# A change to a kernel

A Trainium2 kernel in raw Bass. Each change is traced through the code before it is run; then its result is given, and at the end why.

## The inputs

From the reference program:

~~~python
D_MODEL = 1024
BATCH = 1
SEQ = 128
DEPTH = 1
DEC_BATCH = 1
DEC_SEQ = 512
PAST_LEN = 128
GRID_W = 64
D_RNN = 1024
RNN_HEADS = 16
RNN_HB = D_RNN // RNN_HEADS
CONV_W = 4
RG_C = 8.0
D_POOL = 512
POOL_WINDOWS = (2, 4, 8, 16)
POOL_GROUPS = 4
POOL_GW = D_POOL // POOL_GROUPS
D_IN = 2 * D_RNN + D_POOL + 2 * D_MODEL
PEER_HEADS = 8
PEER_DKEY = 256
PEER_DHALF = PEER_DKEY // 2
N_KEYS = 128
N_EXPERTS = N_KEYS * N_KEYS
PEER_TOPK = 16
PEER_BLOCK = 128
EPS = 1e-6
POS_BASE = 10000.0
kernel_name = 'hybrid_rglru_pool_peer_flow_step'
_drawn_inputs = setup_inputs
def setup_inputs(seed: int = 0) -> dict:
    key = jax.random.key(seed)
    ks = jax.random.split(key, 32)
    f32 = jnp.float32
    def nrm(k, shape, scale):
        return jax.random.normal(k, shape, f32) * scale
    a8 = jax.random.uniform(ks[14], (DEPTH, 2, D_RNN), f32, 0.9, 0.999)
    sig = a8 ** (1.0 / RG_C)
    rg_lambda = jnp.log(sig) - jnp.log1p(-sig)
    return {
        'x_prompt': nrm(ks[0], (BATCH, SEQ, D_MODEL), 1.0),
        'x_sample': nrm(ks[1], (DEC_BATCH, DEC_SEQ, D_MODEL), 1.0),
        'state_rglru': nrm(ks[2], (DEC_BATCH, DEPTH, 2, D_RNN), 0.5),
        'c': nrm(ks[3], (DEC_BATCH, D_MODEL), 1.0),
        'c_ctx': nrm(ks[4], (D_MODEL,), 1.0),
        'norm1_g': 1.0 + nrm(ks[5], (DEPTH, D_MODEL), 0.02),
        'norm2_g': 1.0 + nrm(ks[6], (DEPTH, D_MODEL), 0.02),
        'w_mod': nrm(ks[7], (DEPTH, D_MODEL, 6 * D_MODEL), D_MODEL ** -0.5),
        'b_mod': nrm(ks[8], (DEPTH, 6 * D_MODEL), 0.01),
        'w_in': nrm(ks[9], (DEPTH, D_MODEL, D_IN), D_MODEL ** -0.5),
        'conv_w': nrm(ks[10], (DEPTH, CONV_W, D_RNN), CONV_W ** -0.5),
        'conv_b': nrm(ks[11], (DEPTH, D_RNN), 0.01),
        'rg_wa': nrm(ks[12], (DEPTH, 2, RNN_HEADS, RNN_HB, RNN_HB), RNN_HB ** -0.5),
        'rg_ba': nrm(ks[13], (DEPTH, 2, D_RNN), 0.01),
        'rg_wx': nrm(ks[15], (DEPTH, 2, RNN_HEADS, RNN_HB, RNN_HB), RNN_HB ** -0.5),
        'rg_bx': nrm(ks[16], (DEPTH, 2, D_RNN), 0.01),
        'rg_lambda': rg_lambda,
        'w_up_rnn': nrm(ks[17], (DEPTH, D_RNN, D_MODEL), D_RNN ** -0.5),
        'pool_w': nrm(ks[18], (DEPTH, POOL_GROUPS, POOL_GW, POOL_GW), POOL_GW ** -0.5),
        'pool_b': nrm(ks[19], (DEPTH, D_POOL), 0.01),
        'pool_scale': 1.0 + nrm(ks[20], (DEPTH, D_POOL), 0.02),
        'w_up_pool': nrm(ks[21], (DEPTH, D_POOL, D_MODEL), D_POOL ** -0.5),
        'w_o': nrm(ks[22], (DEPTH, D_MODEL, D_MODEL), D_MODEL ** -0.5),
        'peer_wq': nrm(ks[23], (DEPTH, D_MODEL, PEER_HEADS * PEER_DKEY), D_MODEL ** -0.5),
        'peer_keys': nrm(ks[24], (DEPTH, PEER_HEADS, 2, N_KEYS, PEER_DHALF), PEER_DHALF ** -0.5),
        'peer_u': nrm(ks[25], (DEPTH, N_EXPERTS, D_MODEL), D_MODEL ** -0.5),
        'peer_v': nrm(ks[26], (DEPTH, N_EXPERTS, D_MODEL), 1.0),
        'final_g': 1.0 + nrm(ks[27], (D_MODEL,), 0.02),
    }
def setup_inputs(seed=0):
    import zlib
    import numpy as np
    out = dict(_drawn_inputs(seed))
    spreads = {}
    factors = {'rg_ba': 32.162,
     'rg_bx': 16.334,
     'pool_b': 4.361,
     'pool_scale': 3.482,
     'final_g': 29.426,
     'conv_b': 2.73}
    for name, (base, spread) in spreads.items():
        noise = np.random.default_rng([zlib.crc32(name.encode()), seed]).standard_normal(out[name].shape)
        drawn = base * np.exp(spread * noise) if base else spread * noise
        out[name] = __import__('jax').numpy.asarray(drawn.astype(out[name].dtype))
    for name, factor in factors.items():
        out[name] = (out[name] * factor).astype(out[name].dtype)
    return out
~~~

## The kernel

This version passes the check below. Parts that the changes do not touch are left out, as marked.

~~~python
import concourse.bass as bass
from concourse import mybir
D = 1024
KC = D // 128
TA, TB = 128, 512
T = TA + TB
HALF = T // 2
NT = T // 128
HEADS, TOPK, NKEY = 8, 16, 128
SLOTS = HEADS * TOPK
EPS = 1e-6
RAW, SPL, SBANKS = 4, 2, 2
GAP = 3
W = TA + GAP + TB + 1
WH = W // 2
PADX = 16
PW = PADX + TA + PADX + TB + PADX
BIG = -3.0e38
# ... lines 19 to 26 stand in the diff
S_H1, S_PB, S_A, S_MG, S_H2, S_END = 0, 8, 12, 20, 28, 36
def hold(eng, sem, value, settled):
    eng.wait_ge(sem, value)
    eng.sem_inc(settled, 1)
class Chain:
    def __init__(self, eng, sem, settled):
        self.eng, self.sem, self.settled, self.total, self.base, self.n, self.looping = eng, sem, settled, 0, 0, 0, False
    def enter(self, i, per):
        if not self.looping:
            self.total, self.looping = self.total + self.n, True
        self.base, self.n, self.per = i * per + self.total, 0, per
    def leave(self, times):
        assert self.n == self.per, (self.n, self.per)
        self.total += times * self.per
# ... lines 41 to 52 left out
def build(nc, xT, posT, cT, vecs_d, iota_d, invc_d, gw_d, pw_d, keys_d, wblk, ublk, u_tab, v_tab, ident_d, iota128_d, gel_d, gate_d, yT, st_out):
    f32, f32r, u32 = mybir.dt.float32, mybir.dt.float32r, mybir.dt.uint32
    ALU, ACT, AX = mybir.AluOpType, mybir.ActivationFunctionType, mybir.AxisListType
    ds = bass.ds
    keep = []
    def sb(name, shape, dt=f32):
        g = nc.sbuf_tensor(name, shape, dt)
        t = g.__enter__()
        keep.append(g)
        return t
    def free_to(mark):
        while len(keep) > mark:
            keep.pop().__exit__(None, None, None)
# ... lines 66 to 68 left out
    raw = sb("raw", [128, RAW, D])
    wHi = sb("wHi", [128, SPL, D], f32r)
# ... lines 71 to 74 left out
    ones = sb("ones", [128, 128])
    iota16 = sb("iota16", [128, 16])
    cvec = sb("cvec", [128, KC * 2])
# ... lines 78 to 87 left out
    wf = sb("wf", [128, 2, TB])
    wfHi = sb("wfHi", [128, 2, TB], f32r)
    wfLo = sb("wfLo", [128, 2, TB], f32r)
    free_to(halves_mark)
    hHi = sb("hHi", [128, KC, T], f32r)
    hLo = sb("hLo", [128, KC, T], f32r)
# ... lines 94 to 97 left out
    sq = sb("sq", [128, 2, T])
# ... lines 99 to 113 left out
    free_to(rec_mark)
# ... lines 115 to 121 left out
    free_to(mix_mark)
    aHi = sb("aHi", [128, KC, T], f32r)
    aLo = sb("aLo", [128, KC, T], f32r)
    gy = sb("gy", [128, 2, T])
    sga = gy
    sgb = sb("sgb", [128, 2, T])
# ... lines 128 to 134 stand in the diff
    sw = sb("sw", [128, 2, NKEY])
    s16 = sb("s16", [128, TOPK])
    c16 = sb("c16", [128, TOPK], u32)
    i1f = sb("i1f", [128, 2, NT * TOPK])
    ab = sb("ab", [128, 2, NT * TOPK], u32)
    abf = sb("abf", [128, 2, NT * TOPK])
    esel = abf
    CI = sb("CI", [128, NT * TOPK], u32)
# ... lines 143 to 162 stand in the diff
             "lo_ready prod_done split_free xpp_ready pooled_ready poolmm_done py_ready sp_e sp_ready "
# ... lines 164 to 170 stand in the diff
    s = {n: sem(n) for n in names}
    raw_ld = [sem(f"raw_ld{j}") for j in range(RAW)]
    raw_used = [sem(f"raw_used{j}") for j in range(RAW)]
    psum_free = [sem(f"psum_free{j}") for j in range(4)]
# ... lines 175 to 178 left out
    def vcol(j, n=1):
        return vecs[:, ds(j, n)]
    NSMALL = 10
    @block.sync
    def _(sp_):
        sp_.dma_start(x[:, :, :], xT).then_inc(s["x_ld"], 16)
        for dst, src in ((hs[:, :, 0:TB], posT), (cvec[:, :], cT), (vecs[:, :], vecs_d), (iota16[:, :], iota_d),
# ... lines 186 to 189 left out
        for j in range(RAW):
            sp_.dma_start(raw[:, j, :], wblk[j, :, :]).then_inc(raw_ld[j], 16)
        with sp_.Fori(1, NB // RAW) as i:
            for j in range(RAW):
                sp_.wait_ge(raw_used[j], i)
                sp_.dma_start(raw[:, j, :], wblk[ds(i * RAW + j, 1), :, :].rearrange("a p n -> (a p) n")
                              ).then_inc(raw_ld[j], 16)
        with sp_.Fori(0, NE // RAW) as i:
            for j in range(RAW):
                sp_.wait_ge(raw_used[j], i + B_U // RAW)
                sp_.dma_start(raw[:, j, :], ublk[ds(i * RAW + j, 1), :, :].rearrange("a p n -> (a p) n")
                              ).then_inc(raw_ld[j], 16)
        def value_group(i):
            for j in range(RAW):
                sp_.wait_ge(raw_used[j], i + B_V // RAW)
                sp_.dma_start(raw[:, j, :], v_tab[ds(i * (RAW * 128) + j * 128, 128), :]).then_inc(raw_ld[j], 16)
            if isinstance(i, int):
                for h in range(2):
                    sp_.wait_ge(gel_st[h], 16 * NE // 2)
                    sp_.wait_ge(gate_st[h], 16 * (NT - 1))
            for j in range(4):
                if not isinstance(i, int):
                    sp_.wait_ge(s["wf_ready"], i * 4 + (j - 3))
                for which, src in enumerate((gate_d, gel_d)):
                    sp_.dma_start(gsr[:, j, which, :], src[ds(i * 4 + j, 1), :, :].rearrange("a p n -> (a p) n")
                                  ).then_inc(gs_ld[j], 16)
        value_group(0)
        with sp_.Fori(1, NE // RAW) as i:
            value_group(i)
        sp_.wait_ge(s["st_ready"], 1)
        sp_.dma_start(st_out, stfin[:, :, :]).then_inc(s["st_st"], 16)
        sp_.wait_ge(s["y_ready"], KC)
        sp_.dma_start(yT, hs[:, :, :]).then_inc(s["y_st"], 16)
        sp_.wait_ge(s["st_st"], 16)
# ... lines 224 to 248 stand in the diff
            hold(pool, s["eg_ready"], i + (1 if base == 0 else SLOTS // 8 + 1), s["pool_held"])
        def gather(i, base, n, j, tab):
            hold(pool, s["row_free"], i * n + (base + j + 1), s["pool_held"])
            pool.indirect_dma_start(out=rows[:, j % UR, :], out_offset=None, in_=tab,
                                    in_offset=bass.IndirectOffsetOnAxis(ap=Eg[:, j:j + 1], axis=0)
                                    ).then_inc(row_ld[j % UR], 16)
        pool.wait_ge(s["e_ready"], 1)
# ... lines 256 to 274 stand in the diff
                pe.wait_ge(psum_free[pslot], prior)
            for k in range(kk):
                st = (k == 0)
                for a, (w_, xs) in enumerate(((wHi, (hi, lo)), (wLo, (hi,)))):
                    for b, x_ in enumerate(xs):
                        for h in range(2):
                            last = nc.tensor.matmul(P[pslot][:, h, 0:HALF], w_[:, sl, k * 128:(k + 1) * 128],
                                                    cols(x_, k, h), start=(st and a == 0 and b == 0),
                                                    stop=(k == kk - 1 and a == 1))
            return last
        def norm_sum(n):
            for k in range(KC):
                pe.wait_ge(s["sq_done"], n * KC + k + 1)
                for h in range(2):
# ... lines 289 to 307 stand in the diff
                product(0, B_XP + m, P_XP + m, m % 2, m // 2 if m > 1 else None, hHi, hLo).then_inc(s["prod_done"], 1)
            if m > 0:
                pe.wait_ge(s["pooled_ready"], m)
                if m > 1:
                    pe.wait_ge(s["py_ready"], m - 1)
                for h in range(2):
                    last = nc.tensor.matmul(P[2][:, h, 0:HALF], poolw[:, m - 1, :],
                                            pooled[:, h * HALF:(h + 1) * HALF], start=True, stop=True)
                last.then_inc(s["poolmm_done"], 1)
        def gates(m, d):
# ... lines 318 to 321 left out
            for kind in range(2):
                for h in range(2):
                    last = nc.tensor.matmul(P[2 + kind][:, h, 0:WH], gw[:, (d * 2 + kind) * 8 + m, :],
                                            xc[:, m % 2, h * WH:(h + 1) * WH], start=True, stop=True)
            last.then_inc(s["gates_done"], 1)
        for m in range(KC + 1):
            if m > 0:
                gates(m - 1, 0)
            pr = P_XR + m
            product(0, B_XR + m, pr, pr % 2, pr // 2, hHi, hLo).then_inc(s["prod_done"], 1)
            if m > 0:
                gates(m - 1, 1)
        for m in range(1, KC):
            pr = P_YR + m
            product(0, B_YR + m, pr, pr % 2, pr // 2, hHi, hLo).then_inc(s["prod_done"], 1)
        pe.wait_ge(s["sig_done"], 2 * KC)
        def mix(m):
# ... lines 339 to 358 stand in the diff
            for t in range(NT):
                last = nc.tensor.matmul(P[pr][:, t // 4, (t % 4) * 128:(t % 4 + 1) * 128],
                                        qf[j % 2][:, t * 128:(t + 1) * 128],
                                        keysT[:, ds(i * 4 + j, 1), :].rearrange("p a n -> p (a n)"),
                                        start=True, stop=True)
# ... lines 364 to 370 stand in the diff
            for j in range(4):
                if i * 4 + j < 15:
                    qprod(i, j + 1)
                scores(i, j)
        pe.wait_ge(s["S_ready"], 16)
        for k in range(KC):
            last = nc.tensor.transpose(P[2][:, k // 4, (k % 4) * 128:(k % 4 + 1) * 128], hs[:, k, 0:TA], ident[:, :])
        last.then_inc(s["tr_done"], 1)
        pe.wait_ge(psum_free[0], 30)
        def expert_scores(i, n0, j):
            pe.wait_ge(raw_used[j], i + ((B_U + n0) // 4 + 1))
            pe.wait_ge(s["gel_free"], i * 4 + (n0 + j + 1))
            for k in range(KC):
                for a, (w_, xs) in enumerate(((wHi, (hHi, hLo)), (wLo, (hHi,)))):
                    for b, x_ in enumerate(xs):
                        last = nc.tensor.matmul(P[0][:, j % 2, :], w_[:, j % 2, k * 128:(k + 1) * 128],
                                                x_[:, k, TA:T], start=(k == 0 and a == 0 and b == 0),
                                                stop=(k == KC - 1 and a == 1))
            last.then_inc(s["prod_done"], 1)
# ... lines 390 to 392 left out
        pe.wait_ge(s["sm_ready"], 1)
# ... lines 394 to 397 left out
        last.then_inc(s["tr2_done"], 1)
        with pe.Fori(0, NE // 8) as i:
            for j in range(4):
                expert_scores(i, NE // 2, j)
                for q in range(2):
                    pe.wait_ge(s["oh_ready"], i * 8 + (j * 2 + q + 1))
                    pe.wait_ge(s["bank_free"], i * 8 + (j * 2 + q + 1))
# ... lines 405 to 407 left out
                    last.then_inc(s["gmm_done"], 1)
        def values(i, j, first=False, final=False):
            pe.wait_ge(raw_used[j], i + (B_V // 4 + 1))
            pe.wait_ge(s["wlo_ready"], i * 4 + (j + 1))
# ... lines 412 to 417 left out
            last.then_inc(s["prod_done"], 1)
# ... lines 419 to 423 left out
        for j in range(4):
            values(NE // 4 - 1, j, final=(j == 3))
        pe.wait_ge(s["acc_ready"], 1)
        pe.wait_ge(s["x3_ready"], 1)
        for k in range(KC):
            last = nc.tensor.transpose(P[0][:, k // 4, (k % 4) * 128:(k % 4 + 1) * 128],
                                       acc[:, k * 128:(k + 1) * 128], ident[:, :])
        last.then_inc(s["accT_done"], 1)
        norm_sum(2)
    @block.scalar
    def _(act):
        def actf(out, in_, f, **kw):
            return nc.scalar.activation(out, in_, f, **kw)
        def squares(n):
# ... lines 438 to 447 stand in the diff
                actf(dst[:, ds(k, 1), :], src[:, ds(k, 1), :], ACT.Copy).then_inc(s["hi_ready"], 1)
        def normed(n, scl, sh0):
            act.wait_ge(s["ms_ready"], n + 1)
            actf(rstd[:, :], rstd[:, :], ACT.Sqrt).then_inc(s["std_ready"], 1)
            if scl is None:
                return
            act.wait_ge(s["mod_ready"], n + 1)
            with act.Fori(0, KC) as k:
                act.wait_ge(s["norm_t"], k + (n * KC + 1))
                hk = hs[:, ds(k, 1), :].rearrange("p a n -> p (a n)")
                for g, (c0, c1) in enumerate(((0, TA), (TA, T))):
                    last = actf(hk[:, c0:c1], hk[:, c0:c1], ACT.Identity,
                                scale=scl[:, ds(k, 1), g:g + 1].rearrange("p a n -> p (a n)"),
                                bias=mod[:, ds(k + sh0, 1), g:g + 1].rearrange("p a n -> p (a n)"))
                last.then_inc(s["hF_ready"], 1)
                act.wait_ge(s["hF_ready"], k + (n * KC + 1))
                actf(hHi[:, ds(k, 1), :], hs[:, ds(k, 1), :], ACT.Copy).then_inc(s["hi_ready"], 1)
        act.sem_inc(s["gel_free"], 2)
        act.sem_inc(s["bank_free"], 2)
        act.wait_ge(s["small_ld"], 16 * NSMALL)
        actf(csig[:, :], cvec[:, :], ACT.Sigmoid).then_inc(s["csig_ready"], 1)
        act.wait_ge(s["sp_e"], 1)
        actf(spt[:, 0, :], spt[:, 0, :], ACT.Exp).then_inc(s["act_c"], 1)
# ... lines 471 to 477 stand in the diff
            for (c0, c1, o) in ((0, TA, PADX), (TA, HALF, 2 * PADX), (HALF, T, 2 * PADX)):
                h = c0 // HALF
                last = actf(px[:, c0 + o:c1 + o], P[m % 2][:, h, c0 - h * HALF:c1 - h * HALF], ACT.Copy)
            last.then_inc(psum_free[m % 2], 1)
            act.wait_ge(s["poolmm_done"], m + 1)
            actf(pyf[:, :].rearrange("p (h n) -> p h n", h=2), P[2][:, :, 0:HALF], ACT.Identity,
                 scale=col(V_PS + m), bias=pbias[:, m:m + 1]).then_inc(s["py_ready"], 1)
# ... lines 485 to 490 stand in the diff
            for (c0, c1, o) in ((0, TA, 2), (TA, HALF, 2 + GAP), (HALF, T, 2 + GAP)):
                h = c0 // HALF
                last = actf(xrp[:, m % 2, c0 + o:c1 + o], P[m % 2][:, h, c0 - h * HALF:c1 - h * HALF], ACT.Copy)
            last.then_inc(psum_free[m % 2], 1)
        def sigs(m, d):
# ... lines 496 to 498 left out
            actf(gr[d][:, :, :], P[2][:, :, 0:WH], ACT.Sigmoid, bias=col(V_BA + d * 8 + m)).then_inc(s["act_c"], 1)
            actf(gi[d][:, :, :], P[3][:, :, 0:WH], ACT.Sigmoid, bias=col(V_BX + d * 8 + m)).then_inc(s["sig_done"], 1)
# ... lines 501 to 503 left out
        for m in range(KC):
# ... lines 505 to 507 left out
            sigs(m, 1)
            act.wait_ge(s["act_c"], 1 + 4 * m + 2)
            for d in range(2):
                actf(gr[d][:, :, :], gr[d][:, :, :], ACT.Tanh, scale=sp4[:, d * 8 + m:d * 8 + m + 1]
                     ).then_inc(s["act_c"], 1)
# ... lines 513 to 520 stand in the diff
            actf(gy[:, m % 2, :].rearrange("p (h n) -> p h n", h=2), P[m % 2][:, :, 0:HALF],
                 ACT.Gelu_apprx_tanh).then_inc(psum_free[m % 2], 1)
# ... lines 523 to 541 stand in the diff
            actf(qf[j % 2][:, :].rearrange("p (h n) -> p h n", h=2), P[j % 2][:, :, 0:HALF], ACT.Copy
# ... lines 543 to 553 stand in the diff
                q_out(j + 1)
            s_out(j)
        act.wait_ge(s["tr_done"], 1)
# ... lines 557 to 562 stand in the diff
            actf(gel[:, h, :], P[0][:, h, :], ACT.Gelu_apprx_tanh).then_inc(s["gel_free"], 1)
            act.wait_ge(s["gel_free"], i * 4 + (n0 + j + 3))
            act.dma_start(gel_d[ds(i * 4 + (n0 + j), 1), :, :].rearrange("a p n -> (a p) n"), gel[:, h, :]
                          ).then_inc(gel_st[h], 16)
        for j in range(4):
            gelu_out(0, 0, j)
        with act.Fori(1, NE // 8) as i:
# ... lines 570 to 572 left out
        actf(SC[:, :], SCm[:, :], ACT.Exp).then_inc(s["exp_ready"], 1)
        def gates_out(t, half):
            if not isinstance(t, int):
                act.wait_ge(gate_st[half], t * 16)
                act.sem_inc(s["act_held"], 1)
            with act.Fori(0, 2) as i:
                for j in range(4):
                    ib = i + (t * 4 + half * 2)
                    gelu_out(ib, NE // 2, j)
                    for q in range(2):
                        act.wait_ge(s["gmm_done"], ib * 8 + (j * 2 + q + 1))
                        dst = stage[:, :, ds(i * 32 + (half * 64 + j * 8 + q * 4), 4)].rearrange("p n t -> p t n")
                        actf(dst, P[1][:, q, :].rearrange("p (t n) -> p t n", t=4), ACT.Copy
                             ).then_inc(s["bank_free"], 1)
            act.wait_ge(s["bank_free"], t * 32 + (half * 16 + 18))
            act.dma_start(gate_d[:, :, ds(t * 128 + half * 64, 64)].rearrange("n p t -> p n t"),
                          stage[:, :, half * 64:(half + 1) * 64]).then_inc(gate_st[half], 16)
        gates_out(0, 0)
        gates_out(0, 1)
        with act.Fori(1, 4) as t:
            gates_out(t, 0)
# ... lines 594 to 604 stand in the diff
    @block.vector
    def _(dve):
        V = nc.vector
        ch = Chain(dve, s["dve_c"], s["dve_held"])
        def los(n0, n, dst, hi, src):
            with dve.Fori(0, n) as k:
# ... lines 611 to 618 stand in the diff
            ch.wait()
        def scale(dst, m_sc, vg, ready):
            for g in range(2):
                last = V.scalar_tensor_tensor(out=dst[:, :, g], in0=mod[:, m_sc:m_sc + KC, g], scalar=1.0,
                                              in1=vecs[:, vg:vg + KC], op0=ALU.add, op1=ALU.mult)
            last.then_inc(ready, 1)
        def inv_rms(n):
            dve.wait_ge(s["sq_used"], (n + 1) * KC)
            V.tensor_scalar(rstd[:, :].rearrange("p (h n) -> p h n", h=2), P[2][:, :, 0:HALF], 1.0 / D, EPS,
                            ALU.mult, ALU.add).then_inc(s["ms_ready"], 1)
            dve.wait_ge(s["std_ready"], n + 1)
            ch.step(V.reciprocal(rstd[:, :], rstd[:, :]))
        def normed(n):
            with dve.Fori(0, KC) as k:
                V.tensor_tensor(hs[:, ds(k, 1), :].rearrange("p a n -> p (a n)"),
                                x[:, ds(k, 1), :].rearrange("p a n -> p (a n)"), rstd[:, :], ALU.mult
                                ).then_inc(s["norm_t"], 1)
        V.memset(ones[:, :], 1.0).then_inc(s["ones_ready"], 1)
# ... lines 637 to 639 left out
        V.tensor_tensor(x[:, :, TA:T], x[:, :, TA:T], hs[:, :, 0:TB], ALU.add).then_inc(s["x_ready"], 1)
        dve.wait_ge(s["csig_ready"], 1)
        V.tensor_tensor(cvec[:, :], cvec[:, :], csig[:, :], ALU.mult).then_inc(s["c_ready"], 1)
# ... lines 643 to 646 left out
        dve.wait_ge(s["act_c"], 1)
# ... lines 648 to 650 left out
        ch.step(V.tensor_tensor(z_, z_, e_, ALU.mult))
        ch.step(V.tensor_tensor(z2, z_, z_, ALU.mult))
        ch.step(V.tensor_scalar(e_, z2, 1.0 / 17.0, 1.0 / 15.0, ALU.mult, ALU.add))
        for n in (13, 11, 9, 7, 5, 3, 1):
            ch.step(V.tensor_tensor(e_, e_, z2, ALU.mult))
            ch.step(V.tensor_scalar(e_, e_, 1.0 / n, None, ALU.add))
        ch.step(V.tensor_tensor(e_, e_, z_, ALU.mult))
        ch.step(V.tensor_scalar(z_, lam, -1.0, 0.0, ALU.mult, ALU.max))
        ch.step(V.scalar_tensor_tensor(out=sp[:, :], in0=e_, scalar=2.0, in1=z_, op0=ALU.mult, op1=ALU.add))
        V.tensor_scalar(sp4[:, :], sp[:, :], 4.0, None, ALU.mult).then_inc(s["sp_ready"], 1)
# ... lines 661 to 667 stand in the diff
        for m in range(4):
            dve.wait_ge(psum_free[m % 2], m // 2 + 1)
            src, dst = px, ps1
            step = 0
# ... lines 672 to 695 left out
        def conv(m):
            dve.wait_ge(psum_free[m % 2], P_XR // 2 + m // 2 + 1)
# ... lines 698 to 709 left out
        def direction(m, d):
# ... lines 711 to 733 left out
            if m == KC - 1 and d == 1:
                ins.then_inc(s["st_ready"], 1)
# ... lines 736 to 744 left out
        for m in range(KC):
            dve.wait_ge(psum_free[m % 2], P_YR // 2 + m // 2 + 1)
            V.tensor_tensor(hs[:, m, :], hs[:, m, :], gy[:, m % 2, :], ALU.mult).then_inc(s["a_ready"], 1)
        dve.wait_ge(s["a_ready"], KC)
        los(S_A, KC, aLo, aHi, hs)
        with dve.Fori(0, KC // 2) as i:
            for b in range(2):
                m = i * 2 + b
                dve.wait_ge(psum_free[0], m + 11)
                dve.wait_ge(s["prod_done"], m * 4 + (P_MIX + 2))
                V.tensor_tensor(tm1.rearrange("p (h n) -> p h n", h=2), P[1][:, :, 0:HALF],
# ... lines 756 to 770 stand in the diff
            for (c0, c1, g) in ((0, TA, 0), (TA, HALF, 1), (HALF, T, 1)):
                h = c0 // HALF
                last = V.scalar_tensor_tensor(out=x[:, m, c0:c1], in0=P[pr][:, h, c0 - h * HALF:c1 - h * HALF],
                                              scalar=mod[:, 16 + m, g:g + 1], in1=x[:, m, c0:c1],
# ... lines 775 to 794 stand in the diff
                    V.tensor_copy(sw[:, 0, :], sv[0])
                    ch.step(V.tensor_copy(sw[:, 1, :], sv[1]))
                    each(lambda p: V.max(v8[:, p, 0:8], sw[:, p, :]))
                    each(lambda p: V.max_index(i8[:, p, 0:8], v8[:, p, 0:8], sw[:, p, :]))
# ... lines 799 to 801 left out
                    V.tensor_copy(i1f[:, 0:2, ds(t * TOPK, TOPK)], i8[:, 0:2, :])
# ... lines 803 to 820 left out
                for p in range(2):
                    o4 = oh[:, p, :].rearrange("p (t a b) -> p t a b", t=NT, a=TOPK)
                    i4 = i1f[:, p, :].rearrange("p (t b) -> p t b", t=NT).unsqueeze(2).broadcast_to(
                        [128, NT, TOPK, TOPK])
                    ins = V.tensor_tensor(o4, o4, i4, ALU.mult)
                sel.step(ins)
                for p in range(2):
                    sel.link(V.tensor_reduce(esel[:, p, :], ohs[p], AX.X, ALU.add))
                sel.wait()
                for p in range(2):
                    last = V.tensor_copy(keysel[:, p, :].rearrange("p (t s) -> p t s", t=NT)[:, :, ds(h * TOPK, TOPK)],
# ... lines 832 to 837 stand in the diff
        scm3 = SCm[:, :].rearrange("p (g k) -> p g k", k=TOPK)
        V.tensor_tensor(scm3, sc3, sc3[:, :, 0:1].broadcast_to([128, NT * HEADS, TOPK]), ALU.subtract
                        ).then_inc(s["scm_ready"], 1)
        V.scalar_tensor_tensor(out=E[:, :], in0=keysel[:, 0, 0:SLOTS], scalar=float(NKEY), in1=keysel[:, 1, 0:SLOTS],
                               op0=ALU.mult, op1=ALU.add).then_inc(s["e_ready"], 1)
# ... lines 843 to 845 left out
        V.tensor_tensor(sc3, sc3, den[:, :].unsqueeze(2).broadcast_to([128, NT * HEADS, TOPK]), ALU.mult
                        ).then_inc(s["sm_ready"], 1)
        dve.sem_inc(s["row_free"], UR)
        dve.wait_ge(s["tr2_done"], 1)
        V.tensor_copy(keysel[:, :, TA:T], P[1][:, :, :])
        ch.step(V.tensor_copy(SC[:, TA:T], P[3][:, 0, :]))
        dve.wait_ge(s["htok_ready"], 1)
        with dve.Fori(0, NE // 8) as i:
            for j in range(4):
                for q in range(2):
                    dve.wait_ge(s["bank_free"], i * 8 + (j * 2 + q + 1))
# ... lines 857 to 863 left out
                    last.then_inc(s["oh_ready"], 1)
# ... lines 865 to 870 left out
        dve.wait_ge(s["row_free"], SLOTS + UR)
# ... lines 872 to 875 left out
        with dve.Fori(0, NE // 4) as i:
            for j in range(4):
                dve.wait_ge(gs_ld[j], i * 32 + 32)
                V.tensor_tensor(wf[:, j % 2, :], gsr[:, j, 0, :], gsr[:, j, 1, :], ALU.mult).then_inc(s["wf_ready"], 1)
                dve.wait_ge(row_ld[j], i * 16 + (SLOTS // UR * 16 + 16))
                dve.wait_ge(s["row_free"], i * 4 + (SLOTS + UR + j - 1))
                a_ = acc[:, :] if j % 2 == 0 else accB[:, :]
                V.scalar_tensor_tensor(out=a_, in0=rows[:, j, :], scalar=wgt[:, ds(i * 4 + j, 1)], in1=a_,
                                       op0=ALU.mult, op1=ALU.add).then_inc(s["row_free"], 1)
                dve.wait_ge(s["whi_ready"], i * 4 + (j + 1))
                V.tensor_tensor(wfLo[:, j % 2, :], wf[:, j % 2, :], wfHi[:, j % 2, :].bitcast(f32), ALU.subtract
                                ).then_inc(s["wlo_ready"], 1)
        dve.wait_ge(s["row_free"], 2 * SLOTS + UR)
        V.tensor_tensor(acc[:, :], acc[:, :], accB[:, :], ALU.add).then_inc(s["acc_ready"], 1)
        dve.wait_ge(s["prod_done"], P_V + NE)
# ... lines 891 to 900 left out
        with dve.Fori(0, KC) as k:
            V.scalar_tensor_tensor(out=hs[:, ds(k, 1), :].rearrange("p a n -> p (a n)"),
                                   in0=x[:, ds(k, 1), :].rearrange("p a n -> p (a n)"),
                                   scalar=vecs[:, ds(k + V_FG, 1)], in1=rstd[:, :],
                                   op0=ALU.mult, op1=ALU.mult).then_inc(s["y_ready"], 1)
    block.__exit__(None, None, None)
def layout(inputs):
# ... lines 908 to 912 left out
    def blocks(w, order=None):
        K, M = w.shape
        b = w.reshape(K // 128, 128, M // 128, 128).transpose(2, 1, 0, 3).reshape(M // 128, 128, K)
        return b
# ... lines 917 to 932 left out
    iota = np.broadcast_to(np.arange(16, dtype=np.float32), (128, 16))
    t_all = []
    for L in (TA, TB):
        t = np.arange(L)
        t_all.append([np.minimum(t + w // 2, L) - np.maximum(t - w // 2, 0) for w in (2, 4, 8, 16)])
    cnt = np.concatenate([np.array(t_all[0]), np.array(t_all[1])], 1)
    invc = np.broadcast_to((1.0 / cnt).astype(np.float32)[None], (128, 4, T))
    gw = np.zeros((128, 2, 2, 8, 128), np.float32)
    for kind, name in enumerate(("rg_wa", "rg_wx")):
        w = a[name][0].reshape(2, 8, 2, 64, 64)
        for hh in range(2):
            gw[hh * 64:(hh + 1) * 64, :, kind, :, hh * 64:(hh + 1) * 64] = w[:, :, hh].transpose(2, 0, 1, 3)
    gw = gw.reshape(128, 32, 128)
    pw = a["pool_w"][0].transpose(1, 0, 2)
    keysT = a["peer_keys"][0].reshape(16, NKEY, 128).transpose(2, 0, 1)
# ... lines 948 to 956 stand in the diff
               iota128=np.broadcast_to(np.arange(128, dtype=np.float32), (128, 128)))
    return {k: c_(v, dtype=np.float32) for k, v in out.items()}
def kernel(**inputs):
    import numpy as np
# ... lines 961 to 966 left out
    args.append(nc.dram_tensor("gel_scratch", (NE, 128, TB), f32, kind="Internal").ap())
    args.append(nc.dram_tensor("gate_scratch", (NE, 128, TB), f32, kind="Internal").ap())
# ... lines 969 to 975 left out
~~~

## The check

Each version is built for the chip and then run in the instruction-level simulator with its race detector on. The run must end, and the outputs must be finite and agree with the reference within bounds. A version can fail by a data race, a semaphore race, a deadlock, NaN or inf, wrong values, a read of memory that it has not written, or a refusal by the build. The simulator fills memory that was never written with NaN and refuses most reads of bytes that still belong to an earlier tile.

## Change 1, to the kernel above

~~~diff
--- before.py
+++ after.py
@@ -19,8 +19,7 @@
 UR = 4
 V_N1, V_N2, V_BMOD, V_CW, V_CB, V_BA, V_BX, V_LAM, V_PB, V_PS, V_FG, V_ST, V_END = (
     0, 8, 16, 64, 96, 104, 120, 136, 152, 156, 160, 168, 184)
-B_MOD1, B_XP, B_XR, B_YR, B_MIX, B_G1, B_WO, B_MOD2, B_WQ, NB = (
-    0, 16, 20, 28, 36, 68, 76, 84, 108, 124)
+B_MOD1, B_XP, B_XR, B_YR, B_MIX, B_WO, B_WQ, NB = 0, 16, 20, 28, 36, 100, 108, 124
 NE = 128
 B_U, B_V = NB, NB + NE
 P_XP, P_XR, P_YR, P_MIX, P_WO, P_WQ, P_U, P_V = 0, 4, 12, 20, 52, 60, 76, 204
@@ -128,7 +127,7 @@
     tm1, tm2 = sq[:, 0, :], sq[:, 1, :]
     free_to(base_mark)
     qf = [sq[:, 0, :], sq[:, 1, :]]
-    S = sb("S", [128, 4, NT * NKEY])
+    S01 = sb("S01", [128, 4, NT * NKEY])
     v8 = sb("v8", [128, 2, TOPK])
     i8 = sb("i8", [128, 2, TOPK], u32)
     cand = sb("cand", [128, TOPK * TOPK])
@@ -143,20 +142,23 @@
     oh = sb("oh", [128, 2, NT * TOPK * TOPK])
     free_to(stage_mark)
     stage = sb("stage", [128, NKEY, 128])
+    SCm = sb("SCm", [128, NT * SLOTS])
     keysel = sb("keysel", [128, 2, NT * SLOTS])
     SC = sb("SC", [128, NT * SLOTS])
-    SCm = sb("SCm", [128, NT * SLOTS])
+    htok = sb("htok", [128, D])
+    gel = sb("gel", [128, 2, TB])
+    late_mark = len(keep)
+    S27 = sb("S27", [128, 12, NT * NKEY])
+    free_to(late_mark)
     den = sb("den", [128, NT * HEADS])
     E = sb("E", [128, SLOTS], u32)
     Eg = sb("Eg", [128, 8], u32)
-    htok = sb("htok", [128, D])
     accB = sb("accB", [128, D])
     rows = sb("rows", [128, UR, D])
     actv = sb("actv", [128, SLOTS])
     wgt = sb("wgt", [128, SLOTS])
     ohB = sb("ohB", [128, 2, 4, 128])
     ohA = sb("ohA", [128, 2, 4, 128])
-    gel = sb("gel", [128, 2, TB])
     acc = htok
     P = [nc.psum_tensor(f"P{b}", [128, 2, 512], f32).__enter__() for b in range(4)]
     names = ("x_ld small_ld x_ready ones_ready csig_ready c_ready sq_done sq_used ssq_done ms_ready std_ready norm_t hF_ready hi_ready "
@@ -164,7 +166,7 @@
              "conv_done gates_done sig_done gates_act dir_done hsum_ready gy_ready a_ready sgb_ready merged_ready "
              "x2_ready qf_ready score_done S_ready head_done scm_ready exp_ready tr_done htok_ready "
              "e_ready row_free act_ready gel_ready wgt_ready acc_ready accT_done x3_ready "
-             "y_ready y_st st_st st_ready sel_c dve_c act_c pool_c mod_ready pool_held dve_held act_held eg_ready acc_c gel_free bank_free gmm_done oh_ready sm_ready tr2_done trs_ready wf_ready whi_ready wlo_ready").split()
+             "y_ready y_st st_st st_ready sel_c dve_c act_c pool_c mod_ready pool_held dve_held w_hi act_held eg_ready acc_c gel_free bank_free gmm_done oh_ready sm_ready tr2_done trs_ready wf_ready whi_ready wlo_ready").split()
     gel_st = [sem(f"gel_st{j}") for j in range(2)]
     gate_st = [sem(f"gate_st{j}") for j in range(2)]
     gs_ld = [sem(f"gs_ld{j}") for j in range(4)]
@@ -224,25 +226,13 @@
         sp_.wait_ge(s["y_st"], 16)
     @block.gpsimd
     def _(pool):
-        def split(i, blk, prod, j):
-            pool.wait_ge(raw_ld[j], (i + blk // 4 + 1) * 16)
-            if prod + j >= SPL:
-                pool.wait_ge(s["prod_done"], i * 4 + (prod + j - SPL + 1))
-            pool.sem_inc(s["pool_held"], 1)
-            pool.tensor_copy(wHi[:, j % 2, :], raw[:, j, :]).then_inc(s["pool_c"], 1)
-            pool.wait_ge(s["pool_c"], i * 4 + (prod + j + 1))
+        def low(i, prod, j):
+            pool.wait_ge(s["w_hi"], i * 4 + (prod + j + 1))
             pool.tensor_tensor(wLo[:, j % 2, :], raw[:, j, :], wHi[:, j % 2, :].bitcast(f32),
                                ALU.subtract).then_inc(raw_used[j], 1)
-        def splits(blk, prod, n):
-            with pool.Fori(0, n // 4) as i:
-                for j in range(4):
-                    split(i, blk, prod, j)
-        for j in range(4):
-            split(0, B_XP, P_XP, j)
-        splits(B_XR, P_XR, B_G1 - B_XR)
-        splits(B_WO, P_WO, 8)
-        splits(B_WQ, P_WQ, 16)
-        splits(B_U, P_U, NE // 2)
+        with pool.Fori(0, (P_U + NE // 2) // 4) as i:
+            for j in range(4):
+                low(i, 0, j)
         def indices(i, base, n):
             hold(pool, s["row_free"], i * n + (base + UR), s["pool_held"])
             pool.tensor_copy(Eg[:, 0:n], E[:, ds(i * n + (base % SLOTS), n)]).then_inc(s["eg_ready"], 1)
@@ -256,19 +246,19 @@
         with pool.Fori(0, NE // 8) as i:
             indices(i, 0, 8)
             for j in range(4):
-                split(i, B_U + NE // 2, P_U + NE // 2, j)
+                low(i, P_U + NE // 2, j)
                 gather(i, 0, 8, 2 * j, u_tab)
                 gather(i, 0, 8, 2 * j + 1, u_tab)
         with pool.Fori(0, NE // 4) as i:
             indices(i, SLOTS, 4)
             for j in range(4):
-                split(i, B_V, P_V, j)
+                low(i, P_V, j)
                 gather(i, SLOTS, 4, j, v_tab)
     @block.tensor
     def _(pe):
         def cols(t2, k, h):
             return t2[:, k, h * HALF:(h + 1) * HALF]
-        def product(i, blk, prod, pslot, prior, hi, lo, kk=KC, per=2, lo_at=None):
+        def product(i, blk, prod, pslot, prior, hi, lo, kk=KC):
             j, sl = blk % 4, prod % 2
             pe.wait_ge(raw_used[j], i + (blk // 4 + 1))
             if prior is not None:
@@ -289,19 +279,18 @@
                     last = nc.tensor.matmul(P[2][:, h, 0:HALF], ones[:, :], sq[:, k % 2, h * HALF:(h + 1) * HALF],
                                             start=(k == 0), stop=(k == KC - 1))
                 last.then_inc(s["sq_used"], 1)
-        def modulation(blk, m0, n):
-            with pe.Fori(0, n // 4) as i:
-                for j in range(4):
-                    pe.wait_ge(raw_ld[j], (i + blk // 4 + 1) * 16)
-                    for k in range(KC):
-                        last = nc.tensor.matmul(P[3][:, 1, ds((i * 4 + m0 + j) * 2, 2)],
-                                                raw[:, j, k * 128:(k + 1) * 128],
-                                                cvec[:, 2 * k:2 * k + 2], start=(k == 0), stop=(k == KC - 1))
-                    last.then_inc(raw_used[j], 1)
+        def modulation(i, use, m, j):
+            pe.wait_ge(raw_ld[j], use * 16 + 16)
+            for k in range(KC):
+                last = nc.tensor.matmul(P[3][:, 1, ds(m * 2, 2)], raw[:, j, k * 128:(k + 1) * 128],
+                                        cvec[:, 2 * k:2 * k + 2], start=(k == 0), stop=(k == KC - 1))
+            last.then_inc(raw_used[j], 1)
         pe.wait_ge(s["ones_ready"], 1)
         pe.wait_ge(s["c_ready"], 1)
         norm_sum(0)
-        modulation(B_MOD1, 0, 16)
+        with pe.Fori(0, 4) as i:
+            for j in range(4):
+                modulation(i, i, i * 4 + j, j)
         pe.wait_ge(s["lo_ready"], S_PB)
         for m in range(5):
             if m < 4:
@@ -339,20 +328,23 @@
             for j, (hi, lo, kk) in enumerate(((hHi, hLo, 8), (aHi, aLo, 8), (hHi, hLo, 8), (pbHi, pbLo, 4))):
                 if j == 1:
                     pe.wait_ge(s["lo_ready"], S_MG)
-                product(m, B_MIX + j, P_MIX + j, j, m + (10 if j < 2 else 0), hi, lo, kk).then_inc(s["prod_done"], 1)
-        with pe.Fori(0, KC) as m:
+                product(m * 2, B_MIX + j, P_MIX + j, (0, 1, 2, 1)[j],
+                        (m + 10, m * 2 + 10, m, m * 2 + 11)[j], hi, lo, kk).then_inc(s["prod_done"], 1)
+        mix(0)
+        for j in range(4):
+            modulation(0, B_MIX // 4 + 1, 16 + j, j)
+        with pe.Fori(1, KC) as m:
             mix(m)
-        pe.wait_ge(s["merged_ready"], KC)
-        modulation(B_G1, 16, 8)
+            for j in range(4):
+                modulation(m, m * 2 + (B_MIX // 4 + 1), m * 4 + (16 + j), j)
         pe.wait_ge(s["lo_ready"], S_H2)
         with pe.Fori(0, 2) as i:
             for j in range(4):
-                product(i, B_WO + j, P_WO + j, j % 2, i * 2 + (18 + j // 2), hHi, hLo).then_inc(s["prod_done"], 1)
+                product(i, B_WO + j, P_WO + j, j % 2, i * 2 + (18 + 8 * (j % 2) + j // 2), hHi, hLo).then_inc(s["prod_done"], 1)
         norm_sum(1)
-        modulation(B_MOD2, 24, 24)
         pe.wait_ge(s["lo_ready"], S_END)
         def scores(i, j):
-            pe.wait_ge(psum_free[j % 2], i * 2 + (22 + j // 2 + 1))
+            pe.wait_ge(psum_free[j % 2], i * 2 + (22 + 8 * (j % 2) + j // 2 + 1))
             pr = 2 + j % 2
             if i * 4 + j >= 2:
                 pe.wait_ge(s["S_ready"], i * 4 + j - 1)
@@ -364,7 +356,7 @@
             last.then_inc(s["score_done"], 1)
         def qprod(i, j):
             jj = j % 4
-            product(i if j < 4 else i + 1, B_WQ + jj, P_WQ + jj, j % 2, i * 2 + (22 + j // 2), hHi, hLo
+            product(i if j < 4 else i + 1, B_WQ + jj, P_WQ + jj, j % 2, i * 2 + (22 + 8 * (j % 2) + j // 2), hHi, hLo
                     ).then_inc(s["prod_done"], 1)
         qprod(0, 0)
         for i in range(4):
@@ -438,10 +430,19 @@
             for k in range(KC):
                 c = n * KC + k
                 if n == 1:
-                    act.wait_ge(psum_free[k % 2], 18 + k // 2 + 1)
+                    w_hi(P_WO + k + 2)
+                    act.wait_ge(psum_free[k % 2], 18 + 8 * (k % 2) + k // 2 + 1)
                 if c >= 2:
                     act.wait_ge(s["sq_used"], c - 1)
                 actf(sq[:, k % 2, :], x[:, k, :], ACT.Square).then_inc(s["sq_done"], 1)
+        def w_hi(p, j=None, use=None, sl=None, first=False):
+            if j is None:
+                j, sl, first = p % 4, p % 2, p < SPL
+                use = (p - P_XP + B_XP) // 4 if p < P_WO else (p - P_WO + B_WO) // 4
+            act.wait_ge(raw_ld[j], use * 16 + 16)
+            if not first:
+                act.wait_ge(s["prod_done"], p - 1)
+            actf(wHi[:, sl, :], raw[:, j, :], ACT.Copy).then_inc(s["w_hi"], 1)
         def his(n0, n, dst, src, ready, r0):
             with act.Fori(0, n) as k:
                 act.wait_ge(ready, k + (r0 + 1))
@@ -471,7 +472,10 @@
         act.wait_ge(s["x_ready"], 1)
         squares(0)
         normed(0, scl1, 0)
+        w_hi(0)
+        w_hi(1)
         for m in range(4):
+            w_hi(P_XP + m + 2)
             act.wait_ge(s["prod_done"], m + 1)
             if m >= 1:
                 act.wait_ge(s["pooled_ready"], m)
@@ -485,6 +489,7 @@
             act.wait_ge(s["py_ready"], m + 1)
             actf(pbHi[:, m, :], pyf[:, :], ACT.Copy).then_inc(s["hi_ready"], 1)
         def xr_out(m):
+            w_hi(P_XR + m + 2)
             act.wait_ge(s["prod_done"], P_XR + m + 1)
             if m >= 2:
                 act.wait_ge(s["conv_done"], m - 1)
@@ -513,8 +518,11 @@
             act.wait_ge(s["act_c"], 1 + 4 * m + 4)
             for d in range(2):
                 actf(gs[d][:, :, :], gr[d][:, :, :], ACT.Sqrt).then_inc(s["gates_act"], 1)
+        w_hi(P_YR + 2)
         act.wait_ge(s["dir_done"], 2 * KC)
         for m in range(KC):
+            if m:
+                w_hi(P_YR + m + 2)
             act.wait_ge(s["prod_done"], P_YR + m + 1)
             if m >= 2:
                 act.wait_ge(s["a_ready"], m - 1)
@@ -523,19 +531,26 @@
         his(S_A, KC, aHi, hs, s["a_ready"], 0)
         with act.Fori(0, KC // 2) as i:
             for b in range(2):
-                act.wait_ge(s["prod_done"], (i * 2 + b) * 4 + (P_MIX + 1))
+                m = i * 2 + b
+                u = i * 4 + (B_MIX // 4 + 2 * b)
+                w_hi(m * 4 + (P_MIX + 2), 2, u, 0)
+                act.wait_ge(s["prod_done"], m * 4 + (P_MIX + 1))
                 if b:
                     act.wait_ge(s["merged_ready"], i * 2 + b)
                 actf(sga[:, b, :].rearrange("p (h n) -> p h n", h=2), P[0][:, :, 0:HALF], ACT.Sigmoid
                      ).then_inc(psum_free[0], 1)
-                act.wait_ge(s["prod_done"], (i * 2 + b) * 4 + (P_MIX + 3))
+                w_hi(m * 4 + (P_MIX + 3), 3, u, 1)
+                act.wait_ge(s["prod_done"], m * 4 + (P_MIX + 3))
                 actf(sgb[:, b, :].rearrange("p (h n) -> p h n", h=2), P[2][:, :, 0:HALF], ACT.Sigmoid
                      ).then_inc(psum_free[2], 1)
+                w_hi(m * 4 + (P_MIX + 4), 0, u + 2, 0)
+                w_hi(m * 4 + (P_MIX + 5), 1, u + 2, 1)
         act.wait_ge(s["prod_done"], P_WO)
         his(S_MG, KC, hHi, hs, s["merged_ready"], 0)
         squares(1)
         normed(1, scl2, 24)
         def q_out(j):
+            w_hi(P_WQ + j + 2)
             act.wait_ge(s["prod_done"], P_WQ + j + 1)
             if j >= 2:
                 act.wait_ge(s["score_done"], j - 1)
@@ -543,11 +558,10 @@
                  ).then_inc(psum_free[j % 2], 1)
         def s_out(j):
             act.wait_ge(s["score_done"], j + 1)
-            if j >= 4:
-                act.wait_ge(s["head_done"], (j - 4) // 2 + 1)
             pr = 2 + j % 2
-            actf(S[:, j % 4, 0:512], P[pr][:, 0, :], ACT.Copy)
-            actf(S[:, j % 4, 512:640], P[pr][:, 1, 0:128], ACT.Copy).then_inc(s["S_ready"], 1)
+            S_ = S01[:, j, :] if j < 4 else S27[:, j - 4, :]
+            actf(S_[:, 0:512], P[pr][:, 0, :], ACT.Copy)
+            actf(S_[:, 512:640], P[pr][:, 1, 0:128], ACT.Copy).then_inc(s["S_ready"], 1)
         q_out(0)
         for j in range(16):
             if j < 15:
@@ -557,6 +571,8 @@
         actf(htok[:, :].rearrange("p (h n) -> p h n", h=2), P[2][:, :, :], ACT.Copy).then_inc(s["htok_ready"], 1)
         def gelu_out(i, n0, j):
             h = j % 2
+            jj = (j + 2) % 4
+            w_hi(i * 4 + (P_U + n0 + j + 2), jj, i + ((B_U + n0 + j + 2) // 4), h)
             act.wait_ge(s["prod_done"], i * 4 + (P_U + n0 + j + 1))
             if not (isinstance(i, int) and n0 + j < 2):
                 act.wait_ge(gel_st[h], i * 32 + (n0 + j) // 2 * 16)
@@ -594,11 +610,17 @@
             gates_out(t, 1)
         act.wait_ge(s["act_ready"], 1)
         actf(wgt[:, :], actv[:, :], ACT.Gelu_apprx_tanh).then_inc(s["gel_ready"], 1)
-        with act.Fori(0, NE // 4) as i:
-            for j in range(4):
-                act.wait_ge(s["wf_ready"], i * 4 + (j + 1))
-                act.wait_ge(s["prod_done"], i * 4 + (P_V + j - 1))
-                actf(wfHi[:, j % 2, :], wf[:, j % 2, :], ACT.Copy).then_inc(s["whi_ready"], 1)
+        def value_halves(i, j):
+            if not (isinstance(i, int) and j < 2):
+                w_hi(i * 4 + (P_V + j), j, i + B_V // 4, j % 2)
+            act.wait_ge(s["wf_ready"], i * 4 + (j + 1))
+            act.wait_ge(s["prod_done"], i * 4 + (P_V + j - 1))
+            actf(wfHi[:, j % 2, :], wf[:, j % 2, :], ACT.Copy).then_inc(s["whi_ready"], 1)
+        for j in range(4):
+            value_halves(0, j)
+        with act.Fori(1, NE // 4) as i:
+            for j in range(4):
+                value_halves(i, j)
         act.wait_ge(s["x3_ready"], 2)
         squares(2)
         normed(2, None, 0)
@@ -611,8 +633,8 @@
                 dve.wait_ge(s["hi_ready"], k + (n0 + 1))
                 V.tensor_tensor(dst[:, ds(k, 1), :], src[:, ds(k, 1), :], hi[:, ds(k, 1), :].bitcast(f32),
                                 ALU.subtract).then_inc(s["lo_ready"], 1)
-        def mods(n, blk, m0, cnt):
-            dve.wait_ge(raw_used[3], (blk + cnt) // 4)
+        def mods(use, m0, cnt):
+            dve.wait_ge(raw_used[3], use)
             for g in range(2):
                 ch.link(V.tensor_tensor(mod[:, m0:m0 + cnt, g], P[3][:, 1, 2 * m0 + g:2 * (m0 + cnt):2],
                                         vecs[:, V_BMOD + m0:V_BMOD + m0 + cnt], ALU.add))
@@ -661,7 +683,7 @@
         V.tensor_tensor(pbias[:, :], vecs[:, V_PB:V_PB + 4], vecs[:, V_PS:V_PS + 4], ALU.mult)
         V.memset(px[:, :], 0.0).then_inc(s["xpp_ready"], 1)
         inv_rms(0)
-        mods(0, B_MOD1, 0, 16)
+        mods(B_XP // 4, 0, 16)
         scale(scl1, 8, V_N1, s["mod_ready"])
         normed(0)
         los(S_H1, KC, hLo, hHi, hs)
@@ -756,15 +778,14 @@
                                 sga[:, b, :].rearrange("p (h n) -> p h n", h=2), ALU.mult).then_inc(psum_free[1], 1)
                 dve.wait_ge(psum_free[2], m + 1)
                 dve.wait_ge(s["prod_done"], m * 4 + (P_MIX + 4))
-                V.tensor_tensor(tm2.rearrange("p (h n) -> p h n", h=2), P[3][:, :, 0:HALF],
-                                sgb[:, b, :].rearrange("p (h n) -> p h n", h=2), ALU.mult).then_inc(psum_free[3], 1)
-                dve.wait_ge(psum_free[1], m + 11)
-                dve.wait_ge(psum_free[3], m + 1)
+                V.tensor_tensor(tm2.rearrange("p (h n) -> p h n", h=2), P[1][:, :, 0:HALF],
+                                sgb[:, b, :].rearrange("p (h n) -> p h n", h=2), ALU.mult).then_inc(psum_free[1], 1)
+                dve.wait_ge(psum_free[1], m * 2 + 12)
                 V.tensor_tensor(hs[:, ds(m, 1), :].rearrange("p a n -> p (a n)"), tm1, tm2, ALU.add
                                 ).then_inc(s["merged_ready"], 1)
                 dve.wait_ge(s["merged_ready"], m + 1)
         los(S_MG, KC, hLo, hHi, hs)
-        mods(1, B_G1, 16, 8)
+        mods(B_WO // 4, 16, 32)
         for m in range(KC):
             pr = m % 2
             dve.wait_ge(s["prod_done"], P_WO + m + 1)
@@ -775,20 +796,23 @@
                                               op0=ALU.mult, op1=ALU.add)
             last.then_inc(psum_free[pr], 1)
         inv_rms(1)
-        mods(2, B_MOD2, 24, 24)
         scale(scl2, 32, V_N2, s["mod_ready"])
         normed(1)
         los(S_H2, KC, hLo, hHi, hs)
         sel = Chain(dve, s["sel_c"], s["dve_held"])
         HC = NT * TOPK
-        with dve.Fori(0, HEADS // 2) as hh:
+        def head_pair(hh):
             sel.enter(hh, 2 * 7)
             for par in range(2):
                 h = hh * 2 + par
                 hold(dve, s["S_ready"], hh * 4 + (2 * par + 2), s["dve_held"])
                 with dve.Fori(0, NT) as t:
                     ch.enter(hh * (2 * NT) + (t + par * NT), 13)
-                    sv = [S[:, par * 2 + p, ds(t * NKEY, NKEY)] for p in range(2)]
+                    if isinstance(hh, int):
+                        sv = [S01[:, par * 2 + p, ds(t * NKEY, NKEY)] for p in range(2)]
+                    else:
+                        sv = [S27[:, ds(hh * 4 + (par * 2 + p - 4), 1), ds(t * NKEY, NKEY)]
+                              .rearrange("p a n -> p (a n)") for p in range(2)]
                     def each(fn):
                         ins = [fn(p) for p in range(2)]
                         ch.step(ins[-1])
@@ -832,6 +856,9 @@
                                          esel[:, p, :].rearrange("p (t s) -> p t s", t=NT))
                 last.then_inc(s["head_done"], 1)
             assert sel.n == sel.per
+        head_pair(0)
+        with dve.Fori(1, HEADS // 2) as hh:
+            head_pair(hh)
         dve.wait_ge(s["head_done"], HEADS)
         ch.leave(HEADS * NT)
         sc3 = SC[:, :].rearrange("p (g k) -> p g k", k=TOPK)
@@ -948,9 +975,10 @@
     win, wmod = blocks(a["w_in"][0]), blocks(a["w_mod"][0])
     up_r, up_p = blocks(a["w_up_rnn"][0]), blocks(a["w_up_pool"][0])
     up_p = np.concatenate([up_p, np.zeros_like(up_p)], -1)
-    mix = np.stack([win[20:28], up_r, win[28:36], up_p], 1).reshape(32, 128, D)
-    w_all = np.concatenate([wmod[0:16], win[16:20], win[0:8], win[8:16], mix, wmod[16:24], blocks(a["w_o"][0]),
-                            wmod[24:48], blocks(a["peer_wq"][0])], 0)
+    mix = np.stack([win[20:28], up_r, win[28:36], up_p], 1)
+    mix = np.concatenate([mix, wmod[16:48].reshape(8, 4, 128, D)], 1).reshape(64, 128, D)
+    w_all = np.concatenate([wmod[0:16], win[16:20], win[0:8], win[8:16], mix, blocks(a["w_o"][0]),
+                            blocks(a["peer_wq"][0])], 0)
     ub = blocks(a["peer_u"][0].T)
     out = dict(xT=xT, posT=posT, cT=cT, vecs=vecs, iota=iota, invc=invc, gw=gw, pw=pw, keysT=keysT, wblk=w_all, ublk=ub,
                u_tab=a["peer_u"][0], v_tab=a["peer_v"][0], ident=np.eye(128, dtype=np.float32),
~~~

### Trace

Step 1. The hunks in order.
- Block constants: B_MIX=36, B_WO=100, B_WQ=108, NB=124. Modulation blocks 16..47 move into the mix groups.
- S becomes S01 (4 planes).
- SCm, htok and gel move. S27 (12 planes) lies over den, E, rows and others.
- Semaphore w_hi is new.
- Pool: `split` becomes `low`, so pool writes only wLo and increments raw_used.
- PE: `modulation` takes (i, use, m, j). Mix uses P[0], P[1], P[2], P[1]. Waits on psum_free[1] shift by 8.
- ACT: `w_hi` writes wHi and is placed in squares(1), the XP, XR, YR and mix loops, q_out, gelu_out and the value loop.
- s_out drops its head_done wait.
- DVE: mods takes a use count, tm2 reads P[1], and head_pair(0) is peeled.
- The host layout interleaves mix and wmod.

Step 2. Do ring slots and use counts agree? Product p sits in slot p%4. Mix group m is blocks 36+8m+j, use 9+2m, and its modulation is use 10+2m. The wait in `product(m * 2, B_MIX + j, ...)` is raw_used[j] >= 2m+10, correct. In ACT, `u = i * 4 + (B_MIX // 4 + 2 * b)` gives 9 for m=0, 11 for m=1 and 23 for m=7. There `u + 2` is 25, which is WO use 100//4=25. For p=52 the static formula gives (52-52+100)//4=25; p=60 gives 27 and p=76 gives 31. These match. The layout `wmod[16:48].reshape(8, 4, 128, D)` puts block 16+4m+j at use 10+2m, and PE writes columns 2(16+4m+j). Consistent.

Step 3. Is wLo protected now that pool no longer waits on prod_done? w_hi(p) waits `act.wait_ge(s["prod_done"], p - 1)`, so products 0..p-2 are done, and pool's `pool.wait_ge(s["w_hi"], i * 4 + (prod + j + 1))` follows it. PE reads wHi after raw_used, which follows w_hi. The order carries through.

Step 4. PSUM in mix. For m=0 product 1 waits psum_free[1] >= 10, product 3 waits >= 11 (DVE's tm1), and the merge waits >= 12. For m=1 the values are 12, 13, 14; m=7 ends at 26. WO on P[1] then starts at 18+8=26 and ends at 30; WQ ends at 38. P[0] goes 10, 18, 22, 30, so `pe.wait_ge(psum_free[0], 30)` still fits. P[3] bank 1 now holds only modulation columns 32..95 during mix. The Trainium skill's PSUM page says a starting matmul clears bits and not data, so finished columns survive while each group runs alone. Gate reads of P[3] precede through `pe.wait_ge(s["sig_done"], 2 * KC)`. DVE reads after raw_used[3] >= 25, whose 25th use is the last modulation block, 99. Scores write P[3] only after lo_ready S_END, which DVE raises after mods.

Step 5. Can the mix loop stall? ACT at m=0: w_hi(22) waits prod_done 21; sga; w_hi(23) waits 22; sgb waits 23; w_hi(24) waits 23 and raw_ld[0] use 11. That load needs modulation use 10, which PE does after product 23. Product 23 needs w_hi(23), already issued, and tm1, which needs only sga. No cycle. At m=7 ACT issues w_hi(52) and w_hi(53), after PE's last modulations. After the mix loop the w_hi count is 54.

Step 6. XP, XR and YR. ACT issues w_hi(0), w_hi(1), then w_hi(2) to w_hi(5) in XP, 6 to 13 in xr_out, 14 to 21 in YR. PE product 12 in the last XR trip needs w_hi(12), issued in xr_out(6). No stall is visible in the printed lines.

Step 7. squares(1), the new call inside a loop that has its own PE dependence. PE order is:
`with pe.Fori(0, 2) as i:` eight WO products, p=52..59, then `norm_sum(1)`. Only norm_sum raises sq_used, and norm_sum(0) left it at 8. ACT order per k is w_hi(54+k), a psum_free wait, then `if c >= 2: act.wait_ge(s["sq_used"], c - 1)`, then the square.
- k=0, c=8: w_hi(54) waits prod_done 53, met by product 52. psum_free[0] >= 19 comes from DVE. sq_used >= 7 holds. Count w_hi=55.
- k=1, c=9: w_hi(55) waits 54. psum_free[1] >= 27. sq_used >= 8 holds. Count 56.
- k=2, c=10: w_hi(56) waits 55. psum_free[0] >= 20. sq_used >= 9 is needed. Count 57.

Does something else raise sq_used to 9? The printed increment is `last.then_inc(s["sq_used"], 1)` in norm_sum, and its ninth comes from norm_sum(1), k=0, issued on PE after product 59. Can PE reach it? Products 54, 55 and 56 have their high halves. Product 57 waits raw_used[1] >= 27 (i=1, blk 101, 1+25+1). Uses 0..25 of slot 1 give 26; the 27th is pool's low for p=57, which waits w_hi >= 58. w_hi(57) is issued at k=3, behind the k=2 square in ACT's in-order stream. So ACT waits for PE's norm_sum, PE waits for pool, and pool waits for ACT. The cycle does not depend on timing.

Did the old code have it? There pool made both halves, so all WO products could finish while ACT stood at k=2. The change creates the cycle.

Step 8. Remaining places. S27 is 12*640*4=30720 bytes; the tensors over it take 160+512+32+4096+16384+512+512+4096+4096=30400, so growth is 320 bytes and the total cannot be formed from printed lines. rows and Eg are written after e_ready, after the last S27 read by DVE. head_pair(0) gives ch.enter index t+par*5 and sel base 0; the loop continues at hh*14, so Chain counts agree. Value loop: w_hi(P_V) and w_hi(P_V+1) come from the last gelu_out trips, and the loop resumes at j=2. Never reached.

Step 9. Weighing. No earlier race, wrong count or illegal operand showed in the printed lines; a space refusal over 320 bytes is a small possibility. The certain fault is step 7: the run should stop in the WO phase with ACT at sq_used >= 9, PE at raw_used[1] >= 27 and pool at w_hi >= 58. Forecast: a deadlock.

Verdict before the run: it deadlocks (chance of passing: 3 in 100).

### Result

The version deadlocked.

~~~text
DeadlockException: Deadlock detected!
simulate(): machine quiescent with 19 timeline(s) still parked — deadlock:
  core 0 I-2210: parked on SemWait { wait: SyncWait { sync_type: semaphore, id: 188, ant_name: Some("raw_used1"), wait_mode: sem_ge_reg, wait_value: None, wait_reg: Some("PE_tmp_2152") }, receive_overhead_ns: 12 }
  core 0 I-272: parked on SemWait { wait: SyncWait { sync_type: semaphore, id: 169, ant_name: Some("w_hi"), wait_mode: sem_ge_reg, wait_value: None, wait_reg: Some("Pool_tmp_269") }, receive_overhead_ns: 35 }
  core 0 I-4483: parked on SemWait { wait: SyncWait { sync_type: semaphore, id: 115, ant_name: Some("sq_used"), wait_mode: sem_ge_imm, wait_value: Some(9), wait_reg: None }, receive_overhead_ns: 8 }
  core 0 I-6370: parked on SemWait { wait: SyncWait { sync_type: semaphore, id: 123, ant_name: Some("prod_done"), wait_mode: sem_ge_imm, wait_value: Some(58), wait_reg: None }, receive_overhead_ns: 7 }
[cut]
~~~

## Trying a fix

Step 7 found this cycle. I-4483, at `sq_used` 9, is ACT's k=2 square; PE's `raw_used1` and Pool's `w_hi` close it, and `prod_done` 58 is DVE awaiting product 57. All remaining WO high halves must precede that square.

~~~diff
--- before.py
+++ after.py
@@ -428,8 +428,10 @@
             return nc.scalar.activation(out, in_, f, **kw)
         def squares(n):
+            if n == 1:
+                for k in range(KC):
+                    w_hi(P_WO + k + 2)
             for k in range(KC):
                 c = n * KC + k
                 if n == 1:
-                    w_hi(P_WO + k + 2)
                     act.wait_ge(psum_free[k % 2], 18 + 8 * (k % 2) + k // 2 + 1)
                 if c >= 2:
~~~

ACT now issues w_hi(54) to w_hi(61) before any square; their waits end at `prod_done` 60, which needs only products through 59, pool's halves and DVE's evacuations. The count stays 62, so `q_out` still begins at w_hi(62). The build reached simulation, so space is no longer in doubt. Recounted expert and value loops show no similar cycle; a hidden race or a left-out line remains the risk. Chance of passing: 88 in 100.

The patched version passed the check.

The pass confirms that the cycle is gone; the patched version was not run on a chip. The patch cures the fault but adds more order than needed: all eight `squares(1)` trips now follow product 59, so the first two lose their overlap with the WO products. "Must precede" is too strong, since PE could start `norm_sum(1)` earlier instead. "Needs only" omits the loads: `act.wait_ge(raw_ld[j], use * 16 + 16)`.

## Why change 1 failed

An in-order engine may wait for another engine's increment only if that increment needs none of its own later work. The rule comes from the code's wait counts and in-order streams. In the passing kernel Pool's `split` made both halves, so ACT's stop at k=2 held back no WO product. A chip would likely hang too (not run): the Trainium skill's page on debugging hangs names unsatisfiable semaphore waits as a cause.

The trace in hindsight. The forecast was right, and step 7 decided it; its counts recount correctly. The trace left out DVE, whose wait follows from the same cycle. In step 5 "needs only sga" is too narrow: tm1 also waits for product 21 (`dve.wait_ge(s["prod_done"], m * 4 + (P_MIX + 2))`), but w_hi(23) has already waited for that product, so the finding of no cycle stands. Step 6 rests partly on left-out lines of the XR loop, and step 8 could not total the space. The first result settles that the build and the phases before WO do not stop the run. The patched version's pass shows that the space, the S27 overlay and the value loop satisfy the check.

To carry over. When work that feeds PE moves onto an engine whose loop already waits for PE, run that loop's first trips by hand against PE's issue order, and check that each awaited increment comes before any PE instruction that needs the loop's later trips.
